# A change to a kernel

A Trainium2 kernel in raw Bass. Each change is traced through the code before it is run; then its result is given, and at the end why.

## The inputs

From the reference program:

~~~python
D_MODEL = 1024
BATCH = 1
SEQ = 512
DEPTH = 1
D_PLE = 256
RWKV_WIDTH = D_MODEL // 2
RWKV_HEAD = 64
RWKV_HEADS = RWKV_WIDTH // RWKV_HEAD
DECAY_LORA = 64
AAA_LORA = 64
GATE_LORA = 128
GN_EPS = RWKV_HEAD * 1e-5
DIFF_WIDTH = D_MODEL // 2
DIFF_HEADS = 4
DIFF_HEAD_DIM = DIFF_WIDTH // DIFF_HEADS // 2
SUBLN_EPS = 1e-5
Q_BLOCK = 128
D_FF = 4 * D_MODEL
NORM_EPS = 1e-6
RWKV_COLS = 3 * RWKV_WIDTH + DECAY_LORA + AAA_LORA + GATE_LORA
ATTN_COLS = 3 * DIFF_WIDTH
GATE_COLS = 2 * D_MODEL
IN_COLS = RWKV_COLS + ATTN_COLS + GATE_COLS
PLE_DIM = 256
EPS = 1e-6
GLA_HEADS = 4
GLA_DK = D_MODEL // 2 // GLA_HEADS
GLA_DV = D_MODEL // GLA_HEADS
GLA_RANK = 16
GLA_TAU = 16.0
GLA_CHUNK = 64
GLA_QK_W = GLA_HEADS * GLA_DK
GLA_V_W = GLA_HEADS * GLA_DV
ATT_GROUPS = ((128, 1), (512, 4), (2048, 16))
ATT_HEADS_PER_GROUP = 4
ATT_HEAD_DIM = 128
N_ATT_GROUPS = len(ATT_GROUPS)
N_ATT_HEADS = N_ATT_GROUPS * ATT_HEADS_PER_GROUP
ATT_W = ATT_HEADS_PER_GROUP * ATT_HEAD_DIM
def setup_inputs(seed=0):
    out = dict(first_inputs(seed))
    for name, value in second_inputs(seed + 1).items():
        if name != "x":
            out[name + "_2"] = value
    return out
def setup_inputs(seed=0):
    import zlib
    import numpy as np
    out = dict(_drawn_inputs(seed))
    spreads = {}
    factors = {'rwkv_w2': 8.0,
     'rwkv_a0': 3.804,
     'rwkv_a2': 4.272,
     'rwkv_k_k': 6.357,
     'rwkv_k_a': 3.326,
     'rwkv_lnx_w': 3.485,
     'rwkv_lnx_b': 8.0,
     'lam_k1': 2.745,
     'lam_k2': 4.305,
     'norm_ple_g': 7.851,
     'ln1_2': 4.016,
     'b_a_2': 3.345,
     'gla_gn_2': 22.068,
     'ln2_2': 12.078,
     'ln3_2': 200.0,
     'ln_f_2': 22.675,
     'p_2': 8.0,
     'w_pp_2': 8.0,
     'w_pg_2': 8.0,
     'rel_bias_2': 6.071}
    for name, (base, spread) in spreads.items():
        noise = np.random.default_rng([zlib.crc32(name.encode()), seed]).standard_normal(out[name].shape)
        drawn = base * np.exp(spread * noise) if base else spread * noise
        out[name] = jnp.asarray(drawn.astype(out[name].dtype))
    for name, factor in factors.items():
        out[name] = (out[name] * factor).astype(out[name].dtype)
    return out
~~~

## The kernel

This version passes the check below. Parts that the changes do not touch are left out, as marked.

~~~python
import math
from contextlib import ExitStack
import numpy as np
import concourse.bass as bass
from concourse import mybir
F32 = mybir.dt.float32
F32R = mybir.dt.float32r
ALU = mybir.AluOpType
ACT = mybir.ActivationFunctionType
AX_X = mybir.AxisListType.X
P = 128
SEQ = 512
TT = SEQ // P
D = 1024
DT = D // P
RW = 512
RT = RW // P
NH = 8
HN = 64
CH = 64
NC = SEQ // CH
FF_T = 4 * D // P
FF_H = FF_T // 2
NRW = 14
RING = 4
BANKS = 8
TOGETHER = 3
LEVELS = (1, 2, 4, 8, 16, 32)
GATES = [(name, m) for m in range(DT) for name in ("ga", "gb")]
GATE_STEPS = (1, 4, 7, 10, 12, 14)
GATE_LEVELS = ((0, 2), (0, 4), (1, 3), (2, 2), (2, 4), (3, 3))
LAG = 2
NORM_EPS = 1e-6
DECAY = math.exp(-0.5)
LAMBDA_INIT = 0.8 - 0.6 * math.exp(0.0)
DILS = (1, 4, 16)
STRIDES = (1, 4, 4)
NEG = -1e30
RELW = 384
NWORK = 49
NSLAB = NWORK + 16 + 4 * RING
VEC = {}
_at = 0
for _name, _n in (("norm_mix_g", 8), ("rwkv_mu", 14), ("rwkv_w0", 4), ("rwkv_a0", 4), ("rwkv_k_k", 4),
                  ("rwkv_k_a", 4), ("rwkv_r_k", 4), ("rwkv_lnx_w", 4), ("rwkv_lnx_b", 4),
                  ("lam_q1", 1), ("lam_k1", 1), ("lam_q2", 1), ("lam_k2", 1), ("diff_subln_g", 1),
                  ("norm_mlp_g", 8), ("norm_ple_g", 8), ("final_norm_g", 8), ("ln1_2", 8),
                  ("b_a_2", 4), ("gla_gn_2", 8), ("ln2_2", 8), ("ln3_2", 8), ("ln_f_2", 8)):
    VEC[_name] = (_at, _n)
    _at += _n
NVEC = _at
CON = {}
# ... lines 53 to 57 left out
NCON = _at
def block_counts():
    return [("rwkv", 14), ("qk0", 2), ("v", 4), ("qk1", 6), ("gates", 16), ("pab", 8), ("out", 8), ("ff1", 16), ("ff2", 16), ("ff1b", 16),
            ("ff2b", 16), ("ple", 2), ("gate", 8),
            ("hk", 4), ("hq", 4), ("hv", 8), ("att0", 12), ("hr", 8), ("att", 24), ("gates2", 8), ("merge2", 20), ("out2", 8),
            ("ff1_2", 16), ("ff2_2", 16), ("ff1b_2", 16), ("ff2b_2", 16), ("ple2", 2), ("gate2", 8)]
def block_starts():
    at, out = 0, {}
    for name, n in block_counts():
        out[name] = at
        at += n
    out["end"] = at
    return out
BS = block_starts()
def job_order():
# ... lines 73 to 106 left out
    for m in range(DT):
        j += [("pa", m), ("pb", m)]
    j += tail_jobs(1)
    j += [("ha",)] + [("hk", i) for i in range(TOGETHER)]
# ... lines 111 to 134 left out
def level_gate(t, n):
    return [GATES[len(GATE_STEPS) + GATE_LEVELS.index((t, n))]] if (t, n) in GATE_LEVELS else []
def late_gates():
    return GATES[len(GATE_STEPS) + len(GATE_LEVELS):]
def group_jobs(g):
    if g == 3:
        return [("gg", i // 2) if i % 2 == 0 else None for i in range(2 * DT)]
    return ([("q2", g, i) for i in range(4)] + [("k2", g, i) for i in range(4)]
            + [("v2", g, e, t) for e in range(2) for t in range(TT)])
def tail_jobs(blk):
# ... lines 145 to 151 left out
    for half in range(2):
        j += [("f1", blk, half, i) for i in range(FF_H)]
        j += [("f2", blk, half, m) for m in range(DT)]
    j += [("pp", blk, m) for m in range(2)] + [("ss", first + 1)] + [("pp", blk, m) for m in range(2, DT)]
    j += [("pg", blk, m) for m in range(DT)] + [("ss", first + 2)]
    if blk == 1:
        j += [("ss", 4)]
    return j
def attention_jobs(units, names, comps, filler):
    s, t, o = names
    j = []
    for i in range(len(units) + LAG + 1):
        if i < len(units):
            j += [(s, *units[i], c) for c in range(comps)]
            j += filler[i]
        if LAG <= i < len(units) + LAG:
            j += [(t, *units[i - LAG])]
        if i > LAG:
            j += [(o, *units[i - LAG - 1])]
    return j
def weight_block(job):
# ... lines 173 to 177 left out
    if name in ("av", "hv"):
        return BS["v"] + 2 * at[0] if name == "av" else BS["hv"] + 4 * at[0] + 2 * at[1]
    if name in ("ga", "gb", "pa", "pb"):
        return (BS["gates"] + 2 * at[0] + "ab".index(name[1])) if name[0] == "g" else BS["pab"] + at[0]
    if name in ("at", "gt", "og"):
        start = BS["merge2"] + 5 * (at[0] // 2)
        return start + {"gt": at[0] % 2, "og": 2 + at[0] % 2, "at": 4}[name]
    if name in ("q2", "k2", "v2"):
        start = BS["att0"] if at[0] == 0 else BS["att"] + 12 * (at[0] - 1)
        return start + {"q2": at[1], "k2": 4 + at[1], "v2": 8 + 2 * at[1]}[name]
    if name in ("wo", "f1", "f2", "pp", "pg"):
        blk = "" if at[0] == 1 else "2"
        if name in ("f1", "f2"):
            start = BS[("ff1" if name == "f1" else "ff2") + ("b" if at[1] else "") + ("_2" if blk else "")]
            return start + at[2] * (1 if name == "f1" else 2)
        return BS[{"wo": "out", "pp": "ple", "pg": "gate"}[name] + blk] + (at[1] // 4 if name == "pp" else at[1])
    return None
def two_blocks(nc, stream, xT, pT, p2T, vecs, cons, dist, w2a2, g2, wha, wa2, relc, reltab, sel, scratch, spill, outT):
# ... lines 196 to 206 left out
    with ctx:
        def sb(name, shape):
            return ctx.enter_context(nc.sbuf_tensor(name, shape, F32))
        named = {}
        def sem(name):
            if name not in named:
                named[name] = ctx.enter_context(nc.semaphore(name))
            return named[name]
# ... lines 215 to 217 left out
        def at_tile(name, tile, shape, dtype=F32):
            return nc.alloc_sbuf_tensor_at(name, shape, dtype, offset=slab_at + tile * SEQ * 4)
        work = at_tile("work", 0, [P, NWORK, SEQ])
# ... lines 221 to 238 left out
        psum = [ctx.enter_context(nc.psum_tensor(f"bank{b}", [P, 512], F32)) for b in range(BANKS)]
# ... lines 240 to 245 left out
        def bank(job):
            return psum[place[job][0]]
        def nth(*job):
            return place[job][0]
        def computed(*job):
            b, use = place[job]
            return bank_full[b], use + 1
        def is_drained(*job):
            b, use = place[job]
            return bank_drained[b], use + 1
        def blocks_to(*job):
            return min(begun[job] + RING, BS["end"])
        def V(name, i=0):
            a = VEC[name][0] + i
            return vec[:, a:a + 1]
        def C(name, i=0):
            a, n = CON[name]
            return con[:, a + i * P:a + i * P + min(n, P)]
        def W(i):
            return work[:, i, :]
        def R(i):
            return work_r[:, i, :]
        OMU, OKA, G08 = 0, 14, 18
        LAMP, LAM, ELAM = 19, 21, 24
        NLAM, EPS = 30, 32
        EPSILONS = (NORM_EPS, 1e-5, HN * 1e-5)
# ... lines 272 to 278 left out
        TMP = 45
        WDAD, GD, TANH = 44, 48, 28
        SGD = w2a2_sb[:, :]
        FEAT = {0: KK0, 1: A0, 2: K0, 3: V0}
        OB = [44, 32, 33, 34]
        GB0 = 20
        Y0, G0 = 0, 39
        YL = 43
        ONES = C("ones")
        def tok(q, t):
            return W(39 + t if q == 3 else 36 + q)
        def shift_slot(i):
            return work[:, TMP:TMP + 3, :].rearrange("p a b -> p (a b)")[:, 513 * (i % 2):513 * (i % 2) + 513]
        def grp(tile):
            return tile.rearrange("p (m n) -> p m n", m=4)
        LT = [W(8), W(9)]
        QBT = [W(10), W(11)]
        MT = [W(TMP), W(TMP + 1)]
        QKT = [W(TMP + 2), W(TMP + 3)]
        TG = [bias[:, 0, :], bias[:, 1, :]]
        TTG = [bias[:, 2, :], bias[:, 3, :]]
        XG = [nr[:, 0, :], nr[:, 1, :]]
        def state_at(c):
            return (A0, 0) if c == 1 else (K0, c - 1)
        HQ0, HK0, E0, KTOK, HV, Z0, OG, CUMB = 0, 4, 8, 12, 16, 24, 28, 32
        STATE, SILU = 8, 16
        GROUP = [[4, 5, 6, 7, 36, 37, 38, 39, 40, 41, 42, 43], [0, 1, 2, 3, 8, 9, 10, 11, 12, 13, 14, 15]]
        OUTG = [[24, 25, 26, 27], [44, 0, 1, 2], [8, 9, 10, 11]]
        LR, HA = 12, 36
        OA_HI, OATT = 4, 24
        MERGED, MERGED_HI = 8, 36
        def aq(g, i):
            return W(GROUP[g % 2][i])
        def probs_tile(i, c):
            return (TMP + 2 * (i % 3) if i % 3 < 2 else GB0 + 6) + c
        def gate_home(job):
            return x[:, job[1], :] if job[0] == "ga" else W(GB0 + job[1])
        def perm(ap, g, n=SEQ):
            if STRIDES[g] == 1:
                return ap
            return ap.rearrange("p (i z) -> p z i", z=TT)
        def classed(ap, g):
            if STRIDES[g] == 1:
                return ap
            return ap.rearrange("p (z i) -> p z i", z=TT)
        units1 = [(hh, b) for hh in range(4) for b in range(TT)]
        units2 = {g: [(g, hh, t) for hh in range(4) for t in range(TT)] for g in range(3)}
        LATE_DMAS = {}
        block = ctx.enter_context(nc.Block())
        @block.sync
        def _(sp):
            def load(slot, index, used=None):
                if used is not None:
                    sp.wait_ge(ring_used, used)
                sp.dma_start(ring[:, slot, :, :].rearrange("p k n -> p (k n)"),
                             stream[index, :, :]).then_inc(ring_full[slot], 16)
            for s in range(RING):
                load(s, s)
            turns = (BS["end"] - RING) // RING
            with sp.Fori(1, turns + 1) as turn:
                for s in range(RING):
                    sp.wait_ge(ring_used, turn * RING + (s - RING + 1))
                    sp.dma_start(ring[:, s, :, :].rearrange("p k n -> p (k n)"),
                                 stream[bass.ds(turn * RING + s, 1), :, :].rearrange("a p n -> p (a n)")
                                 ).then_inc(ring_full[s], 16)
            for n in range(RING * (turns + 1), BS["end"]):
                load(n % RING, n, n - RING + 1)
            for m in range(DT):
                sp.wait_ge(sem("y_out"), m + 1)
                sp.dma_start(outT[m * P:(m + 1) * P, :], hf[:, m, :]).then_inc(sem("stored"), 16)
            sp.wait_ge(sem("stored"), 16 * DT)
        @block.gpsimd
        def _(pool):
            for m in range(DT):
                pool.wait_ge(sem("merged1"), m + 1)
                pool.dma_start(x[:, m, :], xT[m * P:(m + 1) * P, :]).then_inc(sem("x_again"), 16)
                pool.wait_ge(sem("x_again"), 16 * (m + 1))
            pool.wait_ge(*is_drained("wo", 1, DT - 1))
            pool.dma_start(work[:, 35:37, :], pT.rearrange("(k p) t -> p k t", p=P)).then_inc(sem("p_in"), 16)
            pool.dma_start(work[0:33, 32:35, 0:RELW], relc).then_inc(sem("relc_in"), 16)
            pool.dma_start(g2_sb[0:16, :], wa2).then_inc(sem("wa2_in"), 16)
            pool.dma_start(w2a2_sb[0:4, :], sel).then_inc(sem("sel_in"), 16)
            for c in range(12):
                pool.wait_ge(*is_drained("rel", c))
                pool.dma_start(scratch[c, 0:P * RELW].rearrange("(p n) -> p n", n=RELW),
                               work[:, 40 + c % 4, 0:RELW]).then_inc(sem(f"rel_out{c}"), 16)
            for c in range(12):
                g, hh = divmod(c, 4)
                pool.wait_ge(sem(f"rel_out{c}"), 16)
                skew = scratch[c, P - 1:P - 1 + P * (RELW - 1)].rearrange("(p n) -> p n", n=RELW - 1)
                if g == 0:
                    src, dst = skew[:, 0:2 * P], bias[:, hh // 2, 2 * P * (hh % 2):2 * P * (hh % 2 + 1)]
                else:
                    src, dst = skew[:, P:2 * P], bias[:, 1 + g, P * hh:P * (hh + 1)]
                pool.dma_start(dst, src).then_inc(sem(f"bias_in{g}"), 16)
            pool.wait_ge(sem("h4"), DT)
            pool.dma_start(spill.rearrange("(k p) t -> p k t", p=P), x[:, :, :]).then_inc(sem("x_out"), 16)
            pool.wait_ge(sem("x_out"), 16)
            for m in range(DT):
                pool.wait_ge(sem("merged2"), m + 1)
                pool.dma_start(x[:, m, :], spill[m * P:(m + 1) * P, :]).then_inc(sem("x_back"), 16)
                pool.wait_ge(sem("x_back"), 16 * (m + 1))
            pool.wait_ge(*is_drained("wo", 2, DT - 1))
            pool.dma_start(work[:, 35:37, :], p2T.rearrange("(k p) t -> p k t", p=P)).then_inc(sem("p2_in"), 16)
            pool.wait_ge(sem("p2_in"), 16)
        @block.tensor
        def _(pe):
            state = {"next": 0, "release": 0, "used": 0}
            def take(*job):
                assert order[state["next"]] == job, (order[state["next"]], job)
                state["next"] += 1
                b, use = place[job]
                if use:
                    pe.wait_ge(bank_drained[b], use)
                return psum[b]
            def finish(ins, *job):
                return ins.then_inc(bank_full[place[job][0]], 1)
            def have(index):
                pe.wait_ge(sem("split_lo"), index + 1)
            def mm(out, lhsT, rhs, start, stop, last=False):
                ins = pe.matmul(out, lhsT, rhs, start=start, stop=stop, skip_group_check=True)
                if state["release"] and not last:
                    state["release"] -= 1
                    ins.then_inc(ring_used, 1)
                return ins
            def done_with(n):
                state["release"] += n
            def project(job, rhs, k0=0, kn=8):
                index = weight_block(job)
                out = take(*job)
                have(index)
                s = index % RING
                for k in range(kn):
                    xk = rhs(k, 0)
                    mm(out[:, :], ring_hi[:, s, k0 + k, :], xk, k == 0, False)
                    mm(out[:, :], ring_lo[:, s, k0 + k, :], xk, False, False)
                for k in range(kn):
                    ins = mm(out[:, :], ring_hi[:, s, k0 + k, :], rhs(k, 1), False, k == kn - 1, k == kn - 1)
                ins.then_inc(bank_full[nth(*job)], 1)
            def plain(hi, lo):
                return lambda k, part: lo(k) if part else hi(k)
# ... lines 420 to 426 left out
                def tokens(part, k):
                    if stride == 1:
                        return part[:, k, t * P:(t + 1) * P]
                    return part[:, k, :].rearrange("p (i z) -> p z i", z=TT)[:, t, :]
# ... lines 431 to 438 left out
            def squares(n):
                out = take("ss", n)
                pe.wait_ge(sem("sq_added"), (DT - 1) * (n + 1))
                pe.matmul(out[:, :], ONES, nr[:, 1, :], start=True, stop=True,
                          skip_group_check=True).then_inc(bank_full[nth("ss", n)], 1)
# ... lines 444 to 458 left out
            def single(job, pairs, cols=SEQ, parts=P):
                for i, (out, lhsT, rhs, start, stop) in enumerate(pairs):
                    ins = mm(out, lhsT, rhs, start, stop, i == len(pairs) - 1)
                ins.then_inc(bank_full[nth(*job)], 1)
# ... lines 463 to 497 left out
            def scores1(hh, b):
                pe.wait_ge(*is_drained("qk", 2 * hh + 1))
                for c in range(2):
                    r = slice(64 * c, 64 * c + 64)
                    out = take("s", hh, b, c)
                    single(("s", hh, b, c), [(out[:, 0:(b + 1) * P], work[r, Q1 + hh, b * P:(b + 1) * P],
                                              work[r, K1 + hh, 0:(b + 1) * P], True, True)])
            def turn1(i, hh, b):
                pe.wait_ge(sem("attn1"), i + 1)
                out = take("t", hh, b)
                for kt in range(b + 1):
                    ins = pe.transpose(out[:, kt * P:(kt + 1) * P],
                                       W(probs_tile(i, 0))[:, kt * P:(kt + 1) * P], ident)
                ins.then_inc(bank_full[nth("t", hh, b)], 1)
            def values1(i, hh, b):
                pe.wait_ge(*is_drained("t", hh, b))
                out = take("o", hh, b)
                single(("o", hh, b), [(out[:, 0:P], work[:, V1 + kt, hh * P:(hh + 1) * P],
                                       nr[:, i % 2, kt * P:(kt + 1) * P], kt == 0, kt == b)
                                      for kt in range(b + 1)])
# ... lines 518 to 529 left out
            def turn_tile(q, t):
                out = take("tr", q, t)
                for m in range(RT):
                    ins = pe.transpose(out[:, m * P:(m + 1) * P],
                                       work[:, FEAT[q] + m, t * P:(t + 1) * P], ident)
                ins.then_inc(bank_full[nth("tr", q, t)], 1)
# ... lines 536 to 557 left out
            def feat(q0, g, m, t):
                return work[64 * g:64 * g + 64, q0 + m, t * P:(t + 1) * P]
# ... lines 560 to 645 left out
                def cell(q0, g, m, c):
                    return work[64 * g:64 * g + 64, q0 + m, c * CH:(c + 1) * CH]
# ... lines 648 to 687 left out
            for m in range(DT):
                project(("pa", m), plain(lambda k: R(OA_HI + k), lambda k: R(Y0 + k)), 0, 4)
                project(("pb", m), plain(lambda k: R(BO0 + k), lambda k: R(OB[k])), 4, 4)
                done_with(1)
            def rel(c):
                out = take("rel", c)
                single(("rel", c), [(out[:, 0:RELW], tab[0:33, c:c + 1].broadcast_to([33, P]),
                                     work[0:33, 32 + c // 4, 0:RELW], True, True)])
            def tail(blk):
                n0 = 1 if blk == 1 else 5
                for m in range(DT):
                    if m == 0:
# ... lines 700 to 702 left out
                if blk == 1:
                    pe.wait_ge(sem("relc_in"), 16)
                    pe.wait_ge(sem("tab_in"), 16)
                    for c in range(4):
                        rel(c)
                squares(n0)
                if blk == 1:
                    for c in range(4, 12):
                        rel(c)
                for half in range(2):
                    if half == 0:
                        project_together([("f1", blk, 0, i) for i in range(TOGETHER)], n0)
                    for i in range(0 if half else TOGETHER, FF_H):
                        project(("f1", blk, half, i), hk)
# ... lines 717 to 735 left out
                for m in range(DT):
                    project(("pp", blk, m), plain(lambda k: R(37 + k), lambda k: R((39, 44)[k])), 2 * (m % 4), 2)
                    if m % 4 == 3:
                        done_with(1)
                    if m == 1:
                        squares(n0 + 1)
                project_together([("pg", blk, m) for m in range(TOGETHER)], n0 + 1)
                for m in range(TOGETHER, DT):
                    project(("pg", blk, m), hk)
                    done_with(1)
                squares(n0 + 2)
            tail(1)
            squares(4)
# ... lines 749 to 776 left out
            def group_job(g, i):
                if g == 3:
                    if i % 2 == 0:
                        project(("gg", i // 2), hk)
                        done_with(1)
                elif i < 8:
                    project((("q2", "k2")[i // 4], g, i % 4), hk)
                    done_with(1)
                else:
                    project_tokens(("v2", g), i // 4 - 2, i % 4, STRIDES[g])
# ... lines 787 to 793 left out
                def hv(m, rows, a, b):
                    return work[rows, HV + 2 * t + m // 2, 256 * (m % 2) + a:256 * (m % 2) + b]
# ... lines 796 to 830 left out
            def scores2(g, m, t):
                wide = g == 0 and t > 0
                out = take("s2", g, m, t, 0)
                lo = (t - 1 if wide else t) * P
                single(("s2", g, m, t, 0), [(out[:, 0:(2 if wide else 1) * P], aq(g, m)[:, t * P:(t + 1) * P],
                                             aq(g, 4 + m)[:, lo:(t + 1) * P], True, True)])
            def turn2(i, g, m, t):
                pe.wait_ge(sem("attn2"), 16 * g + i + 1)
                out = take("t2", g, m, t)
                for kt in range(2 if g == 0 and t > 0 else 1):
                    ins = pe.transpose(out[:, kt * P:(kt + 1) * P],
                                       W(TMP + i % 4)[:, kt * P:(kt + 1) * P], ident)
                ins.then_inc(bank_full[nth("t2", g, m, t)], 1)
            def values2(i, g, m, t):
                pe.wait_ge(*is_drained("t2", g, m, t))
                kts = [t - 1, t] if g == 0 and t > 0 else [t]
                out = take("o2", g, m, t)
                single(("o2", g, m, t), [(out[:, 0:P], aq(g, 8 + kt)[:, m * P:(m + 1) * P],
                                          nr[:, i % 2, n * P:(n + 1) * P], n == 0, n == len(kts) - 1)
                                         for n, kt in enumerate(kts)])
# ... lines 851 to 890 left out
        def _(act):
# ... lines 892 to 901 left out
            def tick():
                count["step"] += 1
                return 1
            def f(out, in_, func, **kw):
                return nc.scalar.activation(out, in_, func, **kw)
            def split_hi(upto):
                for n in range(count["split"], upto):
                    act.wait_ge(ring_full[n % RING], 16 * (n // RING + 1))
                    f(ring_hi[:, n % RING, :, :], ring[:, n % RING, :, :], ACT.Copy).then_inc(sem("split_hi"), 1)
                count["split"] = max(count["split"], upto)
            def high(n, i):
                act.wait_ge(sem(f"f{n}"), i + 1)
                f(h_hi[:, i, :], W(TMP + i % 4), ACT.Copy).then_inc(sem(f"h{n}"), 1)
            def square(n, i):
                if i >= 4:
                    act.wait_ge(sem("sq_added"), (DT - 1) * n + max(i - 4, 1))
                f(W(TMP + i % 4), x[:, i, :], ACT.Square).then_inc(sem("sq"), 1)
            def inverse_roots(dst, jobs, size, eps, announce):
                for n, job in enumerate(jobs):
                    split_hi(blocks_to(*job))
                    act.wait_ge(*computed(*job))
                    f(dst(n), bank(job)[:, :], ACT.Ln, scale=1.0 / size,
                      bias=vx[:, EPS + eps:EPS + eps + 1]).then_inc(bank_drained[nth(*job)], 1)
                for n, job in enumerate(jobs):
                    act.wait_ge(*is_drained(*job))
                    f(dst(n), dst(n), ACT.Exp, scale=-0.5).then_inc(sem(announce), 1)
            def root(n):
                inverse_roots(lambda i: nr[:, 0, :], [("ss", n)], D, 0, "root")
            def highs(n):
                for i in range(DT):
                    high(n, i)
            def high_part(dst, src, announce):
                f(dst, src, ACT.Copy).then_inc(sem(announce), 1)
# ... lines 935 to 954 left out
            def copy_qk(i):
                split_hi(blocks_to("qk", i))
                act.wait_ge(*computed("qk", i))
                f(W((K1 if i % 2 else Q1) + i // 2), bank(("qk", i))[:, :], ACT.Copy,
                        scale=1.0 if i % 2 else 0.125).then_inc(bank_drained[nth("qk", i)], 1)
# ... lines 960 to 989 left out
                act.wait_ge(sem("before"), m + 1)
# ... lines 991 to 1000 left out
            def probs1(i, hh, b):
                n = (b + 1) * P
                for c in range(2):
                    split_hi(blocks_to("s", hh, b, c))
                    act.wait_ge(sem("negmax1"), 2 * i + c + 1)
                    t = W(probs_tile(i, c))[:, 0:n]
                    s = stat[:, 2 * (i % 3) + c, :]
                    f(t, t, ACT.Exp, bias=s[:, 1:2], accum_out=s[:, 2:3]).then_inc(sem("exp1"), 1)
            def copy_turn(i, *job):
                split_hi(blocks_to(*job))
                act.wait_ge(*computed(*job))
                n = P * (job[-1] + 1) if job[0] == "t" else P * (2 if job[1] == 0 and job[3] > 0 else 1)
                f(nr[:, i % 2, 0:n], bank(job)[:, 0:n], ACT.Copy).then_inc(bank_drained[nth(*job)], 1)
            def copy_out1(i, hh, b):
                split_hi(blocks_to("o", hh, b))
                act.wait_ge(*computed("o", hh, b))
                f(work[:, OB[hh], b * P:(b + 1) * P], bank(("o", hh, b))[:, 0:P], ACT.Copy).then_inc(bank_drained[nth("o", hh, b)], 1)
            def copy_raw(dst, *job):
                split_hi(blocks_to(*job))
                act.wait_ge(*computed(*job))
                f(dst, bank(job)[:, :], ACT.Copy).then_inc(bank_drained[nth(*job)], 1)
# ... lines 1022 to 1034 left out
            def copy_tile(q, t):
                split_hi(blocks_to("tr", q, t))
                act.wait_ge(*computed("tr", q, t))
                f(tok(q, t), bank(("tr", q, t))[:, :], ACT.Copy).then_inc(bank_drained[nth("tr", q, t)], 1)
# ... lines 1039 to 1047 left out
            def gate(job):
                split_hi(blocks_to(*job))
                act.wait_ge(*computed(*job))
                f(gate_home(job), bank(job)[:, :], ACT.Sigmoid).then_inc(bank_drained[nth(*job)], 1)
# ... lines 1052 to 1095 left out
            for m in range(DT):
                split_hi(blocks_to("pb", m))
                act.wait_ge(*is_drained("pb", m))
                act.wait_ge(sem("merged1"), m + 1)
                high_part(R(MERGED_HI + m), W(MERGED + m), "merged_hi1")
            def copy_rel(c):
                split_hi(blocks_to("rel", c))
                act.wait_ge(*computed("rel", c))
                if c >= 4:
                    act.wait_ge(sem(f"rel_out{c - 4}"), 16)
                f(work[:, 40 + c % 4, 0:RELW], bank(("rel", c))[:, 0:RELW], ACT.Copy).then_inc(bank_drained[nth("rel", c)], 1)
            def tail(blk):
                n0 = 1 if blk == 1 else 5
                for m in range(DT):
                    split_hi(blocks_to("wo", blk, m))
                    act.wait_ge(*is_drained("wo", blk, m))
                    square(n0, m)
                if blk == 1:
                    for c in range(4):
                        copy_rel(c)
                root(n0)
                for i in range(DT):
                    high(n0, i)
                    if blk == 1:
                        copy_rel(4 + i)
                act.wait_ge(sem(f"l{n0}"), DT)
                for half in range(2):
                    for i in range(FF_H):
# ... lines 1124 to 1139 left out
                for m in range(DT):
                    split_hi(blocks_to("f2", blk, 1, m))
                    act.wait_ge(*is_drained("f2", blk, 1, m))
                    square(n0 + 1, m)
                root(n0 + 1)
                for m in range(DT):
                    split_hi(blocks_to("pp", blk, m))
                    act.wait_ge(*computed("pp", blk, m))
                    f(W(m), bank(("pp", blk, m))[:, :], ACT.Copy).then_inc(bank_drained[nth("pp", blk, m)], 1)
                    high(n0 + 1, m)
                for m in range(DT):
                    split_hi(blocks_to("pg", blk, m))
# ... lines 1152 to 1155 left out
                    if m:
                        act.wait_ge(sem(f"x3_{blk}"), m)
                        if m == 1:
                            act.wait_ge(sem(f"l{n0 + 1}"), DT)
                        square(n0 + 2, m - 1)
                act.wait_ge(sem(f"x3_{blk}"), DT)
                square(n0 + 2, DT - 1)
                root(n0 + 2)
            tail(1)
            for m in range(DT):
# ... lines 1166 to 1252 left out
            def probs2(i, g, m, t):
                n = P * (2 if g == 0 and t > 0 else 1)
                split_hi(blocks_to("s2", g, m, t, 0))
                act.wait_ge(sem("negmax2"), 16 * g + i + 1)
                s = W(TMP + i % 4)[:, 0:n]
                f(s, s, ACT.Exp, bias=stat[:, 4 + i % 4, 1:2],
                       accum_out=lse[:, g, 1, 4 * m + t:4 * m + t + 1]).then_inc(sem("exp2"), 1)
            def copy_out2(i, g, m, t):
                split_hi(blocks_to("o2", g, m, t))
                act.wait_ge(*computed("o2", g, m, t))
                src = bank(("o2", g, m, t))[:, 0:P]
                if STRIDES[g] == 1:
                    dst = W(OUTG[g][m])[:, t * P:(t + 1) * P]
                else:
                    dst = W(OUTG[g][m]).rearrange("p (i z) -> p z i", z=TT)[:, t, :]
                f(dst, src, ACT.Copy).then_inc(bank_drained[nth("o2", g, m, t)], 1)
# ... lines 1269 to 1283 left out
            def gate_tile(m):
                split_hi(blocks_to("gt", m))
                act.wait_ge(*computed("gt", m))
                f(W(TMP + m % 2), bank(("gt", m))[:, :], ACT.Sigmoid).then_inc(bank_drained[nth("gt", m)], 1)
            def high_merged(m):
                split_hi(blocks_to("at", m))
                act.wait_ge(*is_drained("og", m))
                act.wait_ge(sem("merged2"), m + 1)
                high_part(R(MERGED_HI + m), W(MERGED + m), "merged_hi2")
            gate_tile(0)
            gate_tile(1)
            for m in range(DT):
                f(x[:, m, :], x[:, m, :], ACT.Sigmoid).then_inc(sem("sig_gg"), 1)
            for m in range(4):
                split_hi(blocks_to("wb", m, 2))
                act.wait_ge(*is_drained("wb", m, 2))
                act.wait_ge(sem("oatt"), m + 1)
                high_part(R(OA_HI + m), W(OATT + m), "oatt_hi")
            for m in range(DT):
                high_merged(m)
                if m < DT - 2:
                    gate_tile(m + 2)
            tail(2)
        @block.vector
        def _(dve):
            count = {"step": 0, "split": 0}
            v = nc.vector
            def tick():
                count["step"] += 1
                return 1
            def split_lo(upto):
                for n in range(count["split"], upto):
                    dve.wait_ge(sem("split_hi"), n + 1)
                    v.tensor_tensor(ring_lo[:, n % RING, :, :], ring[:, n % RING, :, :], ring_hi[:, n % RING, :, :],
                                    ALU.subtract).then_inc(sem("split_lo"), 1)
                count["split"] = max(count["split"], upto)
            def low_part(dst, src, high, announce):
                v.tensor_tensor(dst, src, high, ALU.subtract).then_inc(sem(announce), 1)
            def add_square(n, i):
                if i:
                    dve.wait_ge(sem("sq"), DT * n + i + 1)
                    if i > 1:
                        dve.wait_ge(sem("sq_added"), (DT - 1) * n + i - 1)
                    v.tensor_tensor(nr[:, 1, :], W(TMP) if i == 1 else nr[:, 1, :], W(TMP + i % 4),
                                    ALU.add).then_inc(sem("sq_added"), 1)
            def scale_of(n):
                split_lo(blocks_to("ss", n))
                dve.wait_ge(sem("root"), n + 1)
            def normed(n, gain, dest, announce):
                scale_of(n)
                for i in range(DT):
                    v.scalar_tensor_tensor(out=dest(i), in0=x[:, i, :], scalar=V(gain, i), in1=nr[:, 0, :],
                                           op0=ALU.mult, op1=ALU.mult).then_inc(sem(announce), 1)
                    if i and n == 3:
                        add_square(4, i - 1)
                if n == 3:
                    add_square(4, DT - 1)
            def norm(n, gain):
                scale_of(n)
                for i in range(DT + 1):
                    if i < DT:
                        if i >= 4:
                            dve.wait_ge(sem(f"h{n}"), i - 3)
                            dve.wait_ge(sem(f"l{n}"), i - 3)
                        v.scalar_tensor_tensor(out=W(TMP + i % 4), in0=x[:, i, :], scalar=V(gain, i), in1=nr[:, 0, :],
                                               op0=ALU.mult, op1=ALU.mult).then_inc(sem(f"f{n}"), 1)
                    if i == 4 and n == 4:
                        split_lo(blocks_to("ha"))
                        dve.wait_ge(*computed("ha"))
                        v.tensor_tensor(work[0:16, HA, :], bank(("ha",))[0:16, :], nr[0:16, 0, :],
                                        ALU.mult).then_inc(bank_drained[nth("ha")], 1)
                    if i:
                        dve.wait_ge(sem(f"h{n}"), i)
                        low_part(h_lo[:, i - 1, :], W(TMP + (i - 1) % 4), h_hi[:, i - 1, :], f"l{n}")
            xt = lambda i: x[:, i, :]
            for i, value in enumerate(EPSILONS):
                v.memset(vx[:, EPS + i:EPS + i + 1], value).then_inc(sem("lamp"), 1)
            dve.wait_ge(sem("vec_in"), 16)
            for e in range(2):
                v.tensor_tensor(vx[:, LAMP + e:LAMP + e + 1], V(f"lam_q{e + 1}"), V(f"lam_k{e + 1}"), ALU.mult).then_inc(sem("lamp"), 1)
            a = VEC["rwkv_mu"][0]
            v.tensor_scalar(vx[:, OMU:OMU + 14], vec[:, a:a + 14], -1.0, 1.0, ALU.mult, ALU.add).then_inc(dve_step, tick())
            a = VEC["rwkv_k_a"][0]
            v.tensor_scalar(vx[:, OKA:OKA + 4], vec[:, a:a + 4], -1.0, 1.0, ALU.mult, ALU.add).then_inc(dve_step, tick())
            v.tensor_scalar(vx[:, G08:G08 + 1], V("diff_subln_g"), 1.0 - LAMBDA_INIT, None, ALU.mult).then_inc(dve_step, tick())
            v.memset(keep[:, :], 1.0).then_inc(dve_step, tick())
            dve.wait_ge(dve_step, count["step"])
            v.memset(keep[:, :].rearrange("p (c n) -> p c n", n=CH)[:, :, 0:1], 0.0).then_inc(dve_step, tick())
            for i in range(1, DT):
                add_square(0, i)
            dve.wait_ge(sem("dist_in"), 16)
            for hh in range(4):
                v.tensor_scalar(bias[:, hh, :], W(16), -2.0 ** (-8.0 * (hh + 1) / 4), None, ALU.mult).then_inc(dve_step, tick())
            split_lo(blocks_to("lam"))
            dve.wait_ge(*is_drained("lam"))
            v.tensor_tensor(vx[:, LAM:LAM + 1], vx[:, ELAM:ELAM + 1], vx[:, ELAM + 1:ELAM + 2], ALU.subtract).then_inc(dve_step, tick())
            dve.wait_ge(dve_step, count["step"])
            v.tensor_scalar(vx[:, NLAM:NLAM + 1], vx[:, LAM:LAM + 1], -1.0, -LAMBDA_INIT, ALU.mult, ALU.add).then_inc(dve_step, tick())
            norm(0, "norm_mix_g")
            dve.wait_ge(sem("l0"), DT)
            dve.wait_ge(sem("wha_in"), 16)
            for k in range(DT):
                v.tensor_scalar(wha_sb[:, k, :], wha_sb[:, k, :], V("ln1_2", k), None, ALU.mult).then_inc(sem("wha_g"), 1)
            for i in range(2):
                v.memset(shift_slot(i)[:, 0:1], 0.0).then_inc(sem("shift_zero"), 1)
            dve.wait_ge(dve_step, count["step"])
            homes = [R0, R0 + 1, R0 + 2, R0 + 3, K0, K0 + 1, K0 + 2, K0 + 3, V0, V0 + 1, V0 + 2, V0 + 3, WDAD, GD]
            for i in range(NRW):
                split_lo(blocks_to("rw", i))
                dve.wait_ge(sem("mu_part"), i + 1)
                if i < 2:
                    dve.wait_ge(sem("shift_zero"), 2)
                v.scalar_tensor_tensor(out=W(homes[i]), in0=bank(("rw", i))[:, :], scalar=vx[:, OMU + i:OMU + i + 1],
                                             in1=shift_slot(i)[:, 0:512], op0=ALU.mult, op1=ALU.add).then_inc(bank_drained[nth("rw", i)], 1)
# ... lines 1398 to 1402 left out
                v.tensor_tensor(W(SIG0 + m), W(CUM0 + m), W(SIG0 + m), ALU.subtract).then_inc(sem("before"), 1)
# ... lines 1404 to 1458 left out
            def mix1(i, hh, b):
                n = (b + 1) * P
                t0, t1 = (W(probs_tile(i, c))[:, 0:n] for c in range(2))
                s0, s1 = (stat[:, 2 * (i % 3) + c, :] for c in range(2))
                dve.wait_ge(sem("exp1"), 2 * i + 2)
                v.reciprocal(s0[:, 3:4], s0[:, 2:3]).then_inc(dve_step, tick())
                v.reciprocal(s1[:, 3:4], s1[:, 2:3]).then_inc(dve_step, tick())
                dve.wait_ge(dve_step, count["step"])
                v.tensor_scalar(t0, t0, s0[:, 3:4], None, ALU.mult).then_inc(dve_step, tick())
                v.tensor_scalar(s1[:, 4:5], s1[:, 3:4], vx[:, NLAM:NLAM + 1], None, ALU.mult).then_inc(dve_step, tick())
                dve.wait_ge(dve_step, count["step"])
                v.scalar_tensor_tensor(out=t0, in0=t1, scalar=s1[:, 4:5], in1=t0, op0=ALU.mult, op1=ALU.add).then_inc(sem("attn1"), 1)
# ... lines 1471 to 1481 left out
            def heads(c):
                return c.unsqueeze(1).broadcast_to([P, 4, P])
            def cells(q0, g, c):
                return work[64 * g:64 * g + 64, q0:q0 + 4, c * CH:(c + 1) * CH]
# ... lines 1486 to 1588 left out
            def merge(blk, m, a, gate_a, b, gate_b, temp):
                split_lo(blocks_to(a, m))
                dve.wait_ge(*computed(a, m))
                v.tensor_tensor(temp[m % 2], bank((a, m))[:, :], gate_a, ALU.mult).then_inc(bank_drained[nth(a, m)], 1)
                split_lo(blocks_to(b, m))
                dve.wait_ge(*computed(b, m))
                v.tensor_tensor(temp[2 + m % 2], bank((b, m))[:, :], gate_b, ALU.mult).then_inc(bank_drained[nth(b, m)], 1)
                split_lo(blocks_to(a, m))
                dve.wait_ge(*is_drained(a, m))
                split_lo(blocks_to(b, m))
                dve.wait_ge(*is_drained(b, m))
                v.tensor_tensor(W(MERGED + m), temp[m % 2], temp[2 + m % 2], ALU.add).then_inc(sem(f"merged{blk}"), 1)
            def low_merged(blk, m):
                dve.wait_ge(sem(f"merged_hi{blk}"), m + 1)
                low_part(R(MERGED + m), W(MERGED + m), R(MERGED_HI + m), f"merged_lo{blk}")
            dve.wait_ge(sem("gates"), len(GATE_STEPS))
            for job in GATES[len(GATE_STEPS):]:
                split_lo(blocks_to(*job))
                dve.wait_ge(*is_drained(*job))
            for m in range(DT):
                if m >= 2:
                    dve.wait_ge(sem("merged1"), m - 1)
                merge(1, m, "pa", x[:, m, :], "pb", W(GB0 + m), [hf[:, i, :] for i in range(4)])
                if m:
                    low_merged(1, m - 1)
            low_merged(1, DT - 1)
            def tail(blk):
                n0 = 1 if blk == 1 else 5
                for m in range(DT):
                    dve.wait_ge(sem("x_again" if blk == 1 else "x_back"), 16 * (m + 1))
                    split_lo(blocks_to("wo", blk, m))
                    dve.wait_ge(*computed("wo", blk, m))
                    v.tensor_tensor(xt(m), bank(("wo", blk, m))[:, :], xt(m), ALU.add).then_inc(bank_drained[nth("wo", blk, m)], 1)
                    if m:
                        add_square(n0, m - 1)
                add_square(n0, DT - 1)
                split_lo(blocks_to("wo", blk, DT - 1))
                dve.wait_ge(*is_drained("wo", blk, DT - 1))
                norm(n0, "norm_mlp_g" if blk == 1 else "ln2_2")
                dve.wait_ge(sem(f"l{n0}"), DT)
                for half in range(2):
                    for i in range(FF_H + 1):
                        n = FF_H * half + i
                        if i < FF_H:
                            split_lo(blocks_to("f1", blk, half, i))
                            dve.wait_ge(*is_drained("f1", blk, half, i))
                            v.tensor_tensor(W(TMP + i % 4), W(TMP + i % 4), W(TMP + i % 4), ALU.mult).then_inc(sem(f"hid{blk}"), 1)
                        if i:
                            dve.wait_ge(sem(f"hid_hi{blk}"), n)
                            low_part(R(FF_H + i - 1), W(TMP + (i - 1) % 4), R(i - 1), f"hid_lo{blk}")
                    if half == 0:
                        for k in range(2):
                            dve.wait_ge(sem("p_hi"), 2 * (blk - 1) + k + 1)
                            low_part(R((39, 44)[k]), W(35 + k), R(37 + k), "p_lo")
                    for m in range(DT):
                        split_lo(blocks_to("f2", blk, half, m))
                        dve.wait_ge(*computed("f2", blk, half, m))
                        if half:
                            split_lo(blocks_to("f2", blk, 0, m))
                            dve.wait_ge(*is_drained("f2", blk, 0, m))
                        v.tensor_tensor(xt(m), bank(("f2", blk, half, m))[:, :], xt(m), ALU.add).then_inc(bank_drained[nth("f2", blk, half, m)], 1)
                        if half and m:
                            add_square(n0 + 1, m - 1)
                add_square(n0 + 1, DT - 1)
                split_lo(blocks_to("f2", blk, 1, DT - 1))
                dve.wait_ge(*is_drained("f2", blk, 1, DT - 1))
                norm(n0 + 1, "norm_ple_g" if blk == 1 else "ln3_2")
                for m in range(DT):
                    split_lo(blocks_to("pg", blk, m))
                    dve.wait_ge(*is_drained("pg", blk, m))
                    split_lo(blocks_to("pp", blk, m))
                    dve.wait_ge(*is_drained("pp", blk, m))
                    v.tensor_tensor(W(m), W(m), W(8 + m % 4), ALU.mult).then_inc(dve_step, tick())
                    dve.wait_ge(dve_step, count["step"])
                    v.tensor_tensor(xt(m), xt(m), W(m), ALU.add).then_inc(sem(f"x3_{blk}"), 1)
                    if m:
                        add_square(n0 + 2, m - 1)
                add_square(n0 + 2, DT - 1)
            tail(1)
            normed(3, "final_norm_g", xt, "h3")
            split_lo(blocks_to("ss", 3))
            dve.wait_ge(sem("h3"), DT)
            norm(4, "ln1_2")
            for m in range(RT):
                split_lo(blocks_to("z", m))
                dve.wait_ge(*computed("z", m))
                v.tensor_scalar(W(Z0 + m), bank(("z", m))[:, :], V("b_a_2", m), None, ALU.add).then_inc(bank_drained[nth("z", m)], 1)
            for m in range(RT):
                dve.wait_ge(sem("ln"), m + 1)
                v.scalar_tensor_tensor(out=W(Z0 + m), in0=W(Z0 + m), scalar=0.0, in1=W(CUMB + m),
                                                  op0=ALU.min, op1=ALU.subtract).then_inc(dve_step, tick())
                dve.wait_ge(dve_step, count["step"])
                v.tensor_tensor_scan(W(CUMB + m), keep[:, :], W(Z0 + m), 0.0, ALU.mult, ALU.add).then_inc(sem("cum2"), 1)
            dc = pc
            chunks = lambda tile: tile.rearrange("p (c n) -> p c n", n=CH)
            for m in range(RT):
                split_lo(blocks_to("hq", 3))
                dve.wait_ge(sem("e_inv"), m + 1)
                v.tensor_copy(dc[:, m, :], chunks(W(E0 + m))[:, :, CH - 1]).then_inc(dve_step, tick())
                split_lo(blocks_to("hq", m))
                dve.wait_ge(*is_drained("hq", m))
                v.tensor_tensor(W(HQ0 + m), W(HQ0 + m), W(E0 + m), ALU.mult).then_inc(sem("gla_q"), 1)
                split_lo(blocks_to("hk", m))
                dve.wait_ge(*is_drained("hk", m))
                v.tensor_tensor(W(Z0 + m), W(Z0 + m), W(HK0 + m), ALU.mult).then_inc(sem("gla_k"), 1)
                v.tensor_copy(ends[:, m, :], chunks(W(CUMB + m))[:, :, CH - 1]).then_inc(dve_step, tick())
                dve.wait_ge(dve_step, count["step"])
                v.tensor_tensor(chunks(W(CUMB + m)), ends[:, m, :].unsqueeze(2).broadcast_to([P, NC, CH]),
                                     chunks(W(CUMB + m)), ALU.subtract).then_inc(sem("to_end"), 1)
            for m in range(RT):
                split_lo(blocks_to("hv", 1, 1, TT - 1))
                dve.wait_ge(sem("e_end"), m + 1)
                v.tensor_tensor(W(HK0 + m), W(HK0 + m), W(CUMB + m), ALU.mult).then_inc(sem("kout"), 1)
            dve.wait_ge(sem("gla_q"), 4)
            for m in range(4):
                v.memset(W(STATE + m // 2)[:, 256 * (m % 2):256 * (m % 2) + 256], 0.0).then_inc(sem("gstate"), 1)
            dve.wait_ge(dve_step, count["step"])
            def gla_update(c):
                for hh in range(2):
                    split_lo(blocks_to("up", c, hh))
# ... lines 1709 to 1770 left out
            def scale2(i, g, m, t):
                n = P * (2 if g == 0 and t > 0 else 1)
                s = W(TMP + i % 4)[:, 0:n]
                st = stat[:, 4 + i % 4, :]
                dve.wait_ge(sem("exp2"), 16 * g + i + 1)
                v.reciprocal(st[:, 3:4], lse[:, g, 1, 4 * m + t:4 * m + t + 1]).then_inc(dve_step, tick())
                dve.wait_ge(dve_step, count["step"])
                v.tensor_scalar(s, s, st[:, 3:4], None, ALU.mult).then_inc(sem("attn2"), 1)
# ... lines 1779 to 1841 left out
def shape_constants():
# ... lines 1843 to 1845 left out
    def put(name, a, k=0):
        at = CON[name][0] + k * P
        con[:, at:at + a.shape[1]] = a
# ... lines 1849 to 1859 left out
    dist = np.where(d >= 0, d, -NEG).astype(np.float32)
    delta = 255 - np.arange(RELW)
    relc = np.zeros((33, 3, RELW), np.float32)
    for g, dil in enumerate(DILS):
        stride = STRIDES[g]
# ... lines 1865 to 1868 left out
        bucket = np.where(n < 16, n, np.minimum(large, 31)).astype(np.int32)
        for m in range(RELW):
            if band[m]:
                relc[bucket[m], g, m] = 1.0
        relc[32, g, :] = np.where(band, 0.0, NEG)
    sel = np.zeros((4, 4 * P), np.float32)
    for k in range(4):
        sel[k, k * P:(k + 1) * P] = 1.0
    return con, dist, relc, sel
def column_blocks(w, n=P):
    k, cols = w.shape
    return w.reshape(k // P, P, cols // n, n).transpose(2, 1, 0, 3).reshape(cols // n, P, k // P * n)
def long_blocks(w):
    k, cols = w.shape
    return (w.reshape(k // D, 8, P, cols // P, P).transpose(3, 0, 2, 1, 4).reshape(cols // P * (k // D), P, D))
# ... lines 1884 to 1891 left out
    def halves(up, down):
        up = column_blocks(up)
        down = long_blocks(down).reshape(DT, 4, P, D)
        out = []
        for h in range(2):
            out += [up[FF_H * h:FF_H * (h + 1)], down[:, 2 * h:2 * h + 2].reshape(2 * DT, P, D)]
        return out
    def four(w):
        return column_blocks(w).reshape(2, 4, P, 2 * P).transpose(0, 2, 1, 3).reshape(2, P, D)
# ... lines 1901 to 1918 left out
def packed_vectors(a):
    out = np.zeros((P, NVEC), np.float32)
    for name, (at, n) in VEC.items():
        vals = a[name].reshape(-1)
        if vals.size < P:
            out[0:vals.size, at] = vals
        else:
            out[:, at:at + n] = vals.reshape(n, P).T
    return out
def kernel(**inputs):
    import concourse.bacc as bacc
    from concourse.bass_utils import run_bass_kernel_spmd as run
    a = {k: np.asarray(v) for k, v in inputs.items()}
    con, dist, relc, sel = shape_constants()
    w_ha = a["w_in_2"][0][:, 3072:3088].reshape(8, P, 16).transpose(1, 0, 2)
    arrays = {
# ... lines 1935 to 1944 left out
        "wa2": a["w_a2_2"][0],
        "relc": relc,
        "reltab": np.concatenate([a["rel_bias_2"], np.ones((1, 12), np.float32)], 0),
        "sel": sel,
# ... lines 1949 to 1951 left out
    args = [nc.dram_tensor(k, v.shape, mybir.dt.from_np(v.dtype), kind="ExternalInput").ap() for k, v in arrays.items()]
    scratch = nc.dram_tensor("scratch", (12, P * RELW + P), F32, kind="Internal").ap()
    spill = nc.dram_tensor("spill", (D, SEQ), F32, kind="Internal").ap()
    outT = nc.dram_tensor("outT", (D, SEQ), F32, kind="ExternalOutput").ap()
# ... lines 1956 to 1959 left out
~~~

## The check

Each version is built for the chip and then run in the instruction-level simulator with its race detector on. The run must end, and the outputs must be finite and agree with the reference within bounds. A version can fail by a data race, a semaphore race, a deadlock, NaN or inf, wrong values, a read of memory that it has not written, or a refusal by the build. The simulator fills memory that was never written with NaN and refuses most reads of bytes that still belong to an earlier tile. The race detector takes semaphore waits and drains, with what follows from them, as order. Queue order serves between TensorE's matmuls and transposes, except in the row-tile case below; on another engine it does not order a compute instruction's write after an earlier compute instruction's read, whatever the distance. It also counts as data races, when nothing orders them, two engines on one PSUM bank and 32-partition quadrant, reads included; two matmuls from different row tiles of one tiling mode into one bank and quadrant; and two Pool instructions in which different Q7 cores both read or both write the same 16 partitions, the cores being counted from each operand's start partition. A wait on an engine's compute instruction covers its earlier compute instructions. Most reads of SBUF or PSUM bytes last written under another tensor's name are refused, padding included.

## Change 1, to the kernel above

~~~diff
--- before.py
+++ after.py
@@ -1338,9 +1338,11 @@
                         add_square(4, i - 1)
                 if n == 3:
                     add_square(4, DT - 1)
-            def norm(n, gain):
+            def norm(n, gain, blocks=0):
                 scale_of(n)
                 for i in range(DT + 1):
+                    if i == 3:
+                        split_lo(blocks)
                     if i < DT:
                         if i >= 4:
                             dve.wait_ge(sem(f"h{n}"), i - 3)
@@ -1652,7 +1654,7 @@
                 add_square(n0 + 1, DT - 1)
                 split_lo(blocks_to("f2", blk, 1, DT - 1))
                 dve.wait_ge(*is_drained("f2", blk, 1, DT - 1))
-                norm(n0 + 1, "norm_ple_g" if blk == 1 else "ln3_2")
+                norm(n0 + 1, "norm_ple_g" if blk == 1 else "ln3_2", blocks_to("pp", blk, DT - 1))
                 for m in range(DT):
                     split_lo(blocks_to("pg", blk, m))
                     dve.wait_ge(*is_drained("pg", blk, m))
~~~

### Trace

1. The diff, in order.
 - Hunk 1: `norm` gains `blocks=0`, and at `i == 3` runs `split_lo(blocks)` before that trip's `scalar_tensor_tensor`. It touches `split_hi` (wait), `split_lo` (increment), `ring`, `ring_hi`, `ring_lo`.
 - Hunk 2: the `norm(n0 + 1, ...)` call in the Vector `tail` passes `blocks_to("pp", blk, DT - 1)`. Semaphores near it are `f2`/`h2`/`l2` for blk 1 and `f6`/`h6`/`l6` for blk 2.

2. Other calls of `norm`. `norm(0, ...)`, `norm(n0, ...)` and `norm(4, ...)` keep 0. `range(count["split"], 0)` is empty and `max` leaves the count alone, so nothing is emitted there.

3. Block numbers for blk 1. Summing `block_counts`: 14, 16, 20, 26, 42, 50, 58, 74, 90, 106, 122. So `BS["ple"]` is 122, and the `ple` blocks are 122 and 123. By `at[1] // 4`, pp 0..3 use 122 and pp 4..7 use 123.

4. The value passed. `blocks_to` is `min(begun[job] + RING, BS["end"])`. The code that fills `begun` is left out. Can printed lines bound it? A value of 124 for pp 7 would ask for block 127, whose load needs `ring_used` 124. That increment rides on the first pg matmul, and pg needs all of `h2`, which ACT gives only after its pp 7 trip; the passing code would hang. So `begun` is at most 123. Its name and its use as the look-ahead limit fit 123, the block that pp 7 is on. `blocks_to` is then 127, that is blocks 0..126.

5. What block 126 needs. Its slot is 126 % 4 = 2, which holds block 122. The sync loop with turn 31, s = 2 waits for `ring_used` 31*4 - 1 = 123. TensorE calls `done_with(1)` after pp 3, and the next `mm`, pp 4's first, carries that increment. Could ACT have split 126 before its pp trips? `root(2)` calls `split_hi(blocks_to("ss", 2))`. Job order puts ss between pp 1 and pp 2, still on block 122, so the limit is 126, covering blocks 122..125 only.

6. ACT trips in `tail(1)`: `split_hi(blocks_to("pp", blk, m))`, wait for pp m, copy, then `high(n0 + 1, m)`, which begins with `act.wait_ge(sem(f"f{n}"), i + 1)`.
 - m = 0: limit 126, needs `f2` ≥ 1.
 - m = 2: limit 126, needs `f2` ≥ 3.
 - m = 3: limit 126, needs `f2` ≥ 4.
 - m = 4: limit 127, the first call that splits block 126 and takes `split_hi` to 127.

7. Vector trips in the changed `norm(2, ...)`. `scale_of` splits low parts through block 125. Trips 0, 1 and 2 each add one to `f2`, giving 3; trips 1 and 2 wait for `h2` 1 and 2, which ACT m = 0 and 1 supply. At i = 3 `split_lo(127)` emits n = 126 with `dve.wait_ge(sem("split_hi"), n + 1)`, 127. The fourth `f2` increment stands behind that wait in the Vector stream.

8. Does anything break the circle? ACT at m = 3 waits for `f2` = 4, while Vector waits for `split_hi` = 127, which ACT issues only in trip m = 4, behind that wait. TensorE may run pp 4 from block 123, whose low part is ready, and the sync engine may then load block 126, but neither raises `split_hi` or `f2`. The only `split_hi` increment is in ACT's own function. Both waits stay unmet on every schedule.

9. Is the circle tied to the trip number? At i = 4 the fourth `f2` would already be issued, so ACT could pass m = 3 and split 126. The placement at 3 falls one increment short.

10. Operands and races of the added subtract: same shapes and engine as the existing `split_lo`. Overwriting `ring_lo` slot 2 follows `ring_used` 123 through `ring_full` and `split_hi`, so block 122's readers are finished. No race there.

11. Weighing. The pp 7 limit rests on the unprinted `begun`: with 122 the call would be empty and harmless, but 123 is the consistent reading, since `done_with(1)` retires 122 before pp 4. The forecast is a deadlock in `tail(1)`: Vector waiting for `split_hi` 127, ACT waiting for `f2` 4.

Verdict before the run: it deadlocks (chance of passing: 6 in 100).

### Result

The version deadlocked.

~~~text
DeadlockException: Deadlock detected!
simulate(): machine quiescent with 20 timeline(s) still parked — deadlock:
  core 0 I-12534: parked on SemWait { wait: SyncWait { sync_type: semaphore, id: 228, ant_name: Some("f2"), wait_mode: sem_ge_imm, wait_value: Some(4), wait_reg: None }, receive_overhead_ns: 8 }
  core 0 I-15735: parked on SemWait { wait: SyncWait { sync_type: semaphore, id: 204, ant_name: Some("split_hi"), wait_mode: sem_ge_imm, wait_value: Some(127), wait_reg: None }, receive_overhead_ns: 7 }
[cut]
~~~

## Trying a fix

Steps 7 to 9 found this circle: the message's `f2` 4 is ACT's wait in `high(2, 3)`, and `split_hi` 127 is Vector's in `split_lo(blocks)`. The repair needs the fourth `f2` increment issued first; `norm` serves both blocks, so one line suffices.

~~~diff
--- before.py
+++ after.py
@@ -1342,5 +1342,5 @@
                 scale_of(n)
                 for i in range(DT + 1):
-                    if i == 3:
+                    if i == 4:
                         split_lo(blocks)
                     if i < DT:
~~~

With four `f2` increments issued, ACT passes `high(2, 3)` and reaches its pp 4 trip, where `split_hi` should reach 127 before `high(2, 4)` asks for `f2` 5. TensorE's first pp 4 matmul frees slot 2 without needing Vector. The risk is the unprinted `begun`: if pp 4 had a lower limit than pp 7, the circle would return at `f2` 5. Both use block 123, so that is unlikely; the second block has the same layout. Chance of passing: 91 in 100.

The patched version passed the check.

The pass confirms that with the split at `i == 4` both engines get through, in both blocks. The forecast's reading of the unprinted `begun` for pp 4 was a guess; the pass shows no circle but prints no limit. The first pp 4 matmul does need Vector, since `have(123)` waits for `split_lo` 124, but Vector issues that increment before its wait for `split_hi` 127, so it adds no circle. The patch cures the fault and gives up one trip of the earlier placement; the split stays inside `norm`. The patched version was not run on a chip.

## Why change 1 failed

The page "PSUM — Partial Sum Buffer" of the Trainium skill gives the ScalarE and VectorE queues as strictly first in, first out: each of the two engines meets its own waits in program order, so an increment issued behind an unmet wait cannot free the other engine. Before the change, Vector split block 126 only after `norm` had issued all its `f2` increments. A chip would hang too, since each increment that would free one engine stands behind the other engine's wait.

The trace in hindsight. The trace's verdict was right, by the real cause; steps 6 to 8 decided it. Step 4's bound also assumed that the first pg matmul needs all of `h2`, but the body of `project_together` is left out, so the printed lines do not prove it. Steps 4 to 6 rested on `begun`, whose filling is left out; the parked value 127 settles that `blocks_to("pp", 1, 7)` covers at least block 126 and that ACT had not yet split that block. Step 9 was tested by the patched version, which splits at i = 4 and passes.

To carry over. When a wait is moved earlier inside a loop that also feeds the awaited engine, count how many increments precede it and in which trip of the other engine the awaited increment is issued; here three `f2` stood against the four needed.
